# Row-tiled schedule for the first value-projection group (mv, g = 0) on the tensor engine

A Trainium2 kernel in raw Bass, reviewed for correctness before it was run.

## The reference

~~~python
import jax, jax.numpy as jnp
from jax import lax
import numpy as np
D_MODEL = 2048
BATCH = 1
SEQ = 256
DEPTH = 1
PLE_DIM = 256
EPS = 1e-6
CONV_CH = D_MODEL // 4
CONV_WIDTH = 31
GLA_HEADS = 4
GLA_DV = D_MODEL // 16
GLA_DK = GLA_DV // 2
GLA_GATE_RANK = 16
GLA_TAU = 16.0
GLA_CHUNK = 64
MOBA_HEADS = 8
MOBA_HD = D_MODEL // 16
MOBA_BLOCK = 256
MOBA_TOPK = 3
MOBA_Q_CHUNK = 64
N_BRANCH = 3
FFN_DIM = ((8 * D_MODEL // 3 + 255) // 256) * 256
FFN_CONV_WIDTH = 3
IN_SIZES = (2 * CONV_CH,
            GLA_HEADS * GLA_DK,
            GLA_HEADS * GLA_DK,
            GLA_HEADS * GLA_DV,
            GLA_HEADS * GLA_DV,
            GLA_GATE_RANK,
            MOBA_HEADS * MOBA_HD,
            MOBA_HEADS * MOBA_HD,
            MOBA_HEADS * MOBA_HD)
IN_COLS = sum(IN_SIZES)
kernel_name = "hybrid_conformer_gla_moba_block"
def rms_norm(x, g):
    xf = x.astype(jnp.float32)
    y = xf * lax.rsqrt(jnp.mean(xf * xf, axis=-1, keepdims=True) + EPS)
    return (y * g.astype(jnp.float32)).astype(x.dtype)
def layer_norm(x, g, b):
    xf = x.astype(jnp.float32)
    mu = jnp.mean(xf, axis=-1, keepdims=True)
    xc = xf - mu
    y = xc * lax.rsqrt(jnp.mean(xc * xc, axis=-1, keepdims=True) + EPS)
    return (y * g.astype(jnp.float32) + b.astype(jnp.float32)).astype(x.dtype)
def causal_dwconv(x, w):
    k_w = w.shape[0]
    s = x.shape[1]
    xp = jnp.pad(x, ((0, 0), (k_w - 1, 0), (0, 0)))
    out = xp[:, k_w - 1:k_w - 1 + s] * w[k_w - 1]
    for j in range(k_w - 1):
        out = out + xp[:, j:j + s] * w[j]
    return out
def conformer_conv_branch(z_glu, conv_w, conv_b, ln_g, ln_b, w_o):
    val, gate = jnp.split(z_glu, 2, axis=-1)
    a = val * jax.nn.sigmoid(gate)
    a = causal_dwconv(a, conv_w) + conv_b
    a = jax.nn.silu(layer_norm(a, ln_g, ln_b))
    return a @ w_o
def gla_branch(q, k, v, r, a_low, w_a2, b_a, norm_g, w_o):
    b_sz, s, _ = q.shape
    n_c = s // GLA_CHUNK
    q = q.reshape(b_sz, s, GLA_HEADS, GLA_DK) * (GLA_DK ** -0.5)
    k = k.reshape(b_sz, s, GLA_HEADS, GLA_DK)
    v = v.reshape(b_sz, s, GLA_HEADS, GLA_DV)
    log_a = jax.nn.log_sigmoid((a_low @ w_a2 + b_a).astype(jnp.float32)) / GLA_TAU
    log_a = log_a.reshape(b_sz, s, GLA_HEADS, GLA_DK)
    def to_chunks(t):
        return t.reshape(b_sz, n_c, GLA_CHUNK, GLA_HEADS, -1).transpose(1, 0, 3, 2, 4).astype(jnp.float32)
    tri = jnp.tril(jnp.ones((GLA_CHUNK, GLA_CHUNK), dtype=bool))
    def step(state, xs):
        qc, kc, vc, lac = xs
        bc = jnp.cumsum(lac, axis=2)
        inter = jnp.einsum('bhtd,bhde->bhte', qc * jnp.exp(bc), state)
        diff = bc[:, :, :, None, :] - bc[:, :, None, :, :]
        decay = jnp.exp(jnp.where(tri[None, None, :, :, None], diff, -jnp.inf))
        attn = jnp.einsum('bhtd,bhsd,bhtsd->bhts', qc, kc, decay)
        intra = jnp.einsum('bhts,bhse->bhte', attn, vc)
        b_last = bc[:, :, -1, :]
        k_dec = kc * jnp.exp(b_last[:, :, None, :] - bc)
        state = state * jnp.exp(b_last)[..., None] + jnp.einsum('bhsd,bhse->bhde', k_dec, vc)
        return state, inter + intra
    state0 = jnp.zeros((b_sz, GLA_HEADS, GLA_DK, GLA_DV), jnp.float32)
    _, o = lax.scan(step, state0, (to_chunks(q), to_chunks(k), to_chunks(v), to_chunks(log_a)))
    o = o.transpose(1, 0, 3, 2, 4).reshape(b_sz, s, GLA_HEADS, GLA_DV).astype(v.dtype)
    o = rms_norm(o, norm_g) * jax.nn.silu(r.reshape(b_sz, s, GLA_HEADS, GLA_DV))
    return o.reshape(b_sz, s, GLA_HEADS * GLA_DV) @ w_o
def moba_branch(q, k, v, q_norm_g, k_norm_g, w_o):
    b_sz, s, _ = q.shape
    q = rms_norm(q.reshape(b_sz, s, MOBA_HEADS, MOBA_HD), q_norm_g).transpose(0, 2, 1, 3)
    k = rms_norm(k.reshape(b_sz, s, MOBA_HEADS, MOBA_HD), k_norm_g).transpose(0, 2, 1, 3)
    v = v.reshape(b_sz, s, MOBA_HEADS, MOBA_HD).transpose(0, 2, 1, 3)
    s_pad = -(-s // MOBA_BLOCK) * MOBA_BLOCK
    pad = ((0, 0), (0, 0), (0, s_pad - s), (0, 0))
    q, k, v = jnp.pad(q, pad), jnp.pad(k, pad), jnp.pad(v, pad)
    n_blk = s_pad // MOBA_BLOCK
    top_k = min(MOBA_TOPK, n_blk)
    kb = k.reshape(b_sz, MOBA_HEADS, n_blk, MOBA_BLOCK, MOBA_HD)
    vb = v.reshape(b_sz, MOBA_HEADS, n_blk, MOBA_BLOCK, MOBA_HD)
    k_mean = jnp.mean(kb.astype(jnp.float32), axis=3)
    n_q = s_pad // MOBA_Q_CHUNK
    q_chunks = q.reshape(b_sz, MOBA_HEADS, n_q, MOBA_Q_CHUNK, MOBA_HD).transpose(2, 0, 1, 3, 4)
    b_idx = jnp.arange(b_sz)[:, None, None, None]
    h_idx = jnp.arange(MOBA_HEADS)[None, :, None, None]
    scale = MOBA_HD ** -0.5
    def chunk(args):
        c, qc = args
        q_pos = c * MOBA_Q_CHUNK + jnp.arange(MOBA_Q_CHUNK)
        q_blk = q_pos // MOBA_BLOCK
        blk_s = jnp.einsum('bhqd,bhnd->bhqn', qc.astype(jnp.float32), k_mean)
        past = jnp.arange(n_blk)[None, :] < q_blk[:, None]
        blk_s = jnp.where(past, blk_s, -jnp.inf)
        top_val, top_idx = lax.top_k(blk_s, top_k)
        sel_ok = jnp.isfinite(top_val)
        k_sel = kb[b_idx, h_idx, top_idx]
        v_sel = vb[b_idx, h_idx, top_idx]
        s_sel = jnp.einsum('bhqd,bhqjkd->bhqjk', qc, k_sel).astype(jnp.float32) * scale
        s_sel = jnp.where(sel_ok[..., None], s_sel, -jnp.inf)
        s_sel = s_sel.reshape(b_sz, MOBA_HEADS, MOBA_Q_CHUNK, top_k * MOBA_BLOCK)
        own_start = (c * MOBA_Q_CHUNK // MOBA_BLOCK) * MOBA_BLOCK
        k_own = lax.dynamic_slice_in_dim(k, own_start, MOBA_BLOCK, axis=2)
        v_own = lax.dynamic_slice_in_dim(v, own_start, MOBA_BLOCK, axis=2)
        s_own = jnp.einsum('bhqd,bhkd->bhqk', qc, k_own).astype(jnp.float32) * scale
        k_pos = own_start + jnp.arange(MOBA_BLOCK)
        s_own = jnp.where(k_pos[None, :] <= q_pos[:, None], s_own, -jnp.inf)
        probs = jax.nn.softmax(jnp.concatenate([s_sel, s_own], axis=-1), axis=-1).astype(v.dtype)
        p_sel = probs[..., :top_k * MOBA_BLOCK].reshape(b_sz, MOBA_HEADS, MOBA_Q_CHUNK, top_k, MOBA_BLOCK)
        p_own = probs[..., top_k * MOBA_BLOCK:]
        return (jnp.einsum('bhqjk,bhqjkd->bhqd', p_sel, v_sel)
                + jnp.einsum('bhqk,bhkd->bhqd', p_own, v_own))
    o = lax.map(chunk, (jnp.arange(n_q), q_chunks))
    o = o.transpose(1, 0, 3, 2, 4).reshape(b_sz, s_pad, MOBA_HEADS * MOBA_HD)[:, :s]
    return o @ w_o
def setup_inputs(seed: int = 0) -> dict:
    key = jax.random.key(seed)
    ks = jax.random.split(key, 32)
    L, D, F = DEPTH, D_MODEL, FFN_DIM
    def w(k, shape, fan_in):
        return jax.random.normal(k, shape, jnp.float32) * (fan_in ** -0.5)
    def gain(k, shape):
        return 1.0 + 0.05 * jax.random.normal(k, shape, jnp.float32)
    def bias(k, shape):
        return 0.01 * jax.random.normal(k, shape, jnp.float32)
    return {
        "x": jax.random.normal(ks[0], (BATCH, SEQ, D), jnp.float32),
        "p": jax.random.normal(ks[1], (DEPTH, BATCH, SEQ, PLE_DIM), jnp.float32),
        "norm_mix_g": gain(ks[2], (L, D)),
        "w_in": w(ks[3], (L, D, IN_COLS), D),
        "conv_w": w(ks[4], (L, CONV_WIDTH, CONV_CH), CONV_WIDTH),
        "conv_b": bias(ks[5], (L, CONV_CH)),
        "conv_ln_g": gain(ks[6], (L, CONV_CH)),
        "conv_ln_b": bias(ks[7], (L, CONV_CH)),
        "w_conv_out": w(ks[8], (L, CONV_CH, D), CONV_CH),
        "gla_w_a2": w(ks[9], (L, GLA_GATE_RANK, GLA_HEADS * GLA_DK), GLA_GATE_RANK),
        "gla_b_a": bias(ks[10], (L, GLA_HEADS * GLA_DK)),
        "gla_norm_g": gain(ks[11], (L, GLA_DV)),
        "w_gla_out": w(ks[12], (L, GLA_HEADS * GLA_DV, D), GLA_HEADS * GLA_DV),
        "moba_q_norm_g": gain(ks[13], (L, MOBA_HD)),
        "moba_k_norm_g": gain(ks[14], (L, MOBA_HD)),
        "w_moba_out": w(ks[15], (L, MOBA_HEADS * MOBA_HD, D), MOBA_HEADS * MOBA_HD),
        "w_gate": w(ks[16], (L, D, N_BRANCH * D), D),
        "b_gate": bias(ks[17], (L, N_BRANCH * D)),
        "w_out": w(ks[18], (L, D, D), D),
        "norm_ffn_g": gain(ks[19], (L, D)),
        "w_up": w(ks[20], (L, D, 2 * F), D),
        "ffn_conv_w": w(ks[21], (L, FFN_CONV_WIDTH, 2 * F), FFN_CONV_WIDTH),
        "w_down": w(ks[22], (L, F, D), F),
        "norm_ple_g": gain(ks[23], (L, D)),
        "w_ple_gate": w(ks[24], (L, D, D), D),
        "w_ple": w(ks[25], (L, PLE_DIM, D), PLE_DIM),
    }
def reference(x, p, norm_mix_g, w_in, conv_w, conv_b, conv_ln_g, conv_ln_b, w_conv_out,
              gla_w_a2, gla_b_a, gla_norm_g, w_gla_out, moba_q_norm_g, moba_k_norm_g, w_moba_out,
              w_gate, b_gate, w_out, norm_ffn_g, w_up, ffn_conv_w, w_down,
              norm_ple_g, w_ple_gate, w_ple):
    b_sz, s, d = x.shape
    offsets = np.cumsum(IN_SIZES)[:-1].tolist()
    for i in range(DEPTH):
        h = rms_norm(x, norm_mix_g[i])
        z = h @ w_in[i]
        z_glu, gq, gk, gv, gr, ga, mq, mk, mv = jnp.split(z, offsets, axis=-1)
        y_a = conformer_conv_branch(z_glu, conv_w[i], conv_b[i], conv_ln_g[i], conv_ln_b[i], w_conv_out[i])
        y_b = gla_branch(gq, gk, gv, gr, ga, gla_w_a2[i], gla_b_a[i], gla_norm_g[i], w_gla_out[i])
        y_c = moba_branch(mq, mk, mv, moba_q_norm_g[i], moba_k_norm_g[i], w_moba_out[i])
        gates = jax.nn.sigmoid(h @ w_gate[i] + b_gate[i]).reshape(b_sz, s, N_BRANCH, d)
        merged = gates[:, :, 0] * y_a + gates[:, :, 1] * y_b + gates[:, :, 2] * y_c
        x = x + merged @ w_out[i]
        h = rms_norm(x, norm_ffn_g[i])
        u = causal_dwconv(h @ w_up[i], ffn_conv_w[i])
        u_g, u_v = jnp.split(u, 2, axis=-1)
        x = x + (jax.nn.silu(u_g) * u_v) @ w_down[i]
        g = jax.nn.sigmoid(rms_norm(x, norm_ple_g[i]) @ w_ple_gate[i])
        x = x + g * (p[i] @ w_ple[i])
    return x
_drawn_inputs = setup_inputs
def setup_inputs(seed=0):
    import zlib
    import numpy as np
    out = dict(_drawn_inputs(seed))
    spreads = {}
    factors = {'conv_b': 8.0,
     'conv_ln_g': 3.001,
     'conv_ln_b': 27.555,
     'gla_b_a': 22.222,
     'gla_norm_g': 3.374,
     'moba_q_norm_g': 8.0,
     'moba_k_norm_g': 8.0,
     'b_gate': 8.0,
     'norm_ple_g': 26.56}
    for name, (base, spread) in spreads.items():
        noise = np.random.default_rng([zlib.crc32(name.encode()), seed]).standard_normal(out[name].shape)
        drawn = base * np.exp(spread * noise) if base else spread * noise
        out[name] = __import__('jax').numpy.asarray(drawn.astype(out[name].dtype))
    for name, factor in factors.items():
        out[name] = (out[name] * factor).astype(out[name].dtype)
    return out
~~~

## The kernel before

This version passed the check below.

Parts that the change does not touch are left out, as marked.

~~~python
import numpy as np
import concourse.bass as bass
from concourse import mybir
F32 = mybir.dt.float32
F32R = mybir.dt.float32r
ALU = mybir.AluOpType
ACT = mybir.ActivationFunctionType
AX_X = mybir.AxisListType.X
P = 128
D = 2048
S = 256
TT = S // P
KD = D // P
EPS = 1e-6
CONV_CH = D // 4
TAPS = 31
GLA_HEADS, GLA_DK, GLA_DV, GLA_RANK, GLA_TAU, GLA_CHUNK = 4, 64, 128, 16, 16.0, 64
HEADS, HD = 8, 128
PLE = 256
FFN = 5632
FT = FFN // P
FFN_TAPS = 3
RING = 4
W = 512
CH = 1024
QD = 4
C_VAL, C_GATE, C_QK, C_GV, C_GR, C_GA, C_MQ, C_MK, C_MV = 0, 512, 1024, 1536, 2048, 2560, 2576, 3600, 4624
GROUPS = []
# ... lines 29 to 45 left out
PLEG = DOWN2 + 4 * K2 // 2
END = PLEG + 32
GROUP_AT = {}
# ... lines 49 to 51 left out
FIRST = {(name, g): c0 for name, g, c0, _ in GROUPS}
LAST = {(name, g): c0 + k - 1 for name, g, c0, k in GROUPS}
NUMBER = {(name, g): n for n, (name, g, _, _) in enumerate(GROUPS)}
N_STRAIGHT = len(GROUPS)
PAR = 10
GLU = 19
DECAY = 28
SILU_R = LAST["gr", 0] + 5
CONV_LN = 57
GLA = 70
MOBA = FIRST["yB", 0]
U_H = 0
U_A = U_H + 8
U_B = U_A + 1
U_C = U_B + 1
U_P = U_C + HEADS
U_M = U_P + 1
U_X1 = U_M + 4
U_F = U_X1 + 4
U_X2 = U_F + PAIRS1 + PAIRS2
R_MIX, R_CB, R_LG, R_LB, R_GLA, R_Q, R_K, R_FFN, R_PLE, R_ALL = 0, 16, 20, 24, 28, 29, 30, 31, 47, 63
START = 8
STAT_CONV = 8
MASKED = -1e30
def trunk(nc, x, p, norm_mix_g, w_in, conv_w, conv_b, conv_ln_g, conv_ln_b, w_conv_out,
# ... lines 77 to 79 left out
    KB = 1024
# ... lines 81 to 112 left out
    def ar(name, shape, kb, dtype=F32):
        return at(name, shape, dtype, arena + int(kb * KB))
    junk = ar("junk", [P, 4 * TT, W], 48)
    pst = ar("pst", [P, 6, P], 32)
# ... lines 117 to 127 left out
    mk = ar("mk", [P, HEADS, S], 40)
    mv = ar("mv", [P, TT, HEADS * HD], 48)
    gqk = ar("gqk", [P, 4 * S], 56)
    gv = ar("gv", [P, TT, W], 60)
    gr = ar("gr", [P, QD, S], 64)
    bc = ar("bc", [P, 2 * S], 68)
    ex = ar("ex", [P, 2 * S], 70)
    lqk = ar("lqk", [P, 4 * S], 72)
    alow = ar("alow", [GLA_RANK, S], 72)
    wa2 = ar("wa2", [GLA_RANK, S], 73)
    brow = ar("brow", [1, S], 74)
    att = ar("att", [P, 3 * GLA_HEADS, P], 76)
    tmpg = ar("tmpg", [P, QD * S], 82)
    gt = ar("gt", [P, TT, W], 86)
    ktok = ar("ktok", [P, TT, W], 48)
    o_hi = ar("o_hi", [P, QD, S], 68, F32R)
    o_lo = ar("o_lo", [P, QD, S], 72, F32R)
    c_hi = ar("c_hi", [P, HEADS, S], 56, F32R)
    c_lo = ar("c_lo", [P, HEADS, S], 64, F32R)
    sc = ar("sc", [P, 2, 3 * P], 82)
    pT = ar("pT", [P, 2, 3 * P], 78)
    m_hi = ar("m_hi", [P, KD, S], 32, F32R)
    m_lo = ar("m_lo", [P, KD, S], 48, F32R)
    p_hi = ar("p_hi", [P, 2, S], 64, F32R)
    p_lo = ar("p_lo", [P, 2, S], 66, F32R)
    ptok = ar("ptok", [P, TT, PLE], 76)
    sqx = ar("sqx", [P, TT, W], 0)
    upg = ar("upg", [P, QD, 2 + S], 0)
    upv = ar("upv", [P, QD, 2 + S], 4.25)
    cg = ar("cg", [P, QD, S], 8.5)
    cv = ar("cv", [P, QD, S], 12.5)
    tg = ar("tg", [P, QD, S], 16.5)
    f_hi = ar("f_hi", [P, K1, S], 20.5, F32R)
    f_lo = ar("f_lo", [P, K1, S], 44.5, F32R)
    ple = ar("ple", [P, TT, D], 68.5)
    gt2 = ar("gt2", [P, TT, W], 8.5)
    fin = ar("fin", [P, 2, TT, W], 36.5)
    psum = nc.alloc_psum_tensor("psum", [P, 8, 512], F32)
    acc = [psum[:, b:b + 2, :].rearrange("p b (j s) -> p (b j) s", j=2) for b in (0, 6)]
    fa = psum[:, 2:4, :]
    fb = psum[:, 4:6, :]
    wide = [psum[:, QD * i:QD * i + QD, :] for i in range(2)]
    def flat(t):
        return t[:].rearrange("p a b -> p (a b)")
    def sem(name):
        return nc.alloc_semaphore(name)
    chunk_landed = [sem(f"chunk_landed{i}") for i in range(RING)]
    chunk_high, chunk_split, chunk_used = sem("chunk_high"), sem("chunk_split"), sem("chunk_used")
    taken = [sem("taken0"), sem("taken1")]
    unit_full, unit_high, unit_split = sem("unit_full"), sem("unit_high"), sem("unit_split")
    x_landed = [sem(f"x_landed{q}") for q in range(4)]
    x_first, first_high, first_split = sem("x_first"), sem("first_high"), sem("first_split")
    gain_landed, par_landed, p_landed = sem("gain_landed"), sem("par_landed"), sem("p_landed")
    out_landed = [sem("out_landed0"), sem("out_landed1")]
    consts = sem("consts")
    ms_ready, rs_ready = sem("ms_ready"), sem("rs_ready")
    gain_turned, gain_ready, par_turned, par_ready = (
        sem(n) for n in ("gain_turned", "gain_ready", "par_turned", "par_ready"))
    ssq_ready = sem("ssq_ready")
    xq_turned = sem("xq_turned")
    rx_ready = sem("rx_ready")
    glu_ready, glu_turned, glu_taken = sem("glu_ready"), sem("glu_turned"), sem("glu_taken")
    gqk_turned, gqk_ready = sem("gqk_turned"), sem("gqk_ready")
    gr_ready, gr_turned, gr_taken = sem("gr_ready"), sem("gr_turned"), sem("gr_taken")
    rs_spread, rb_ready = sem("rs_spread"), sem("rb_ready")
    act_step, dve_step, pool_step = sem("act_step"), sem("dve_step"), sem("pool_step")
    la_sums, la_abs, la_exp, la_ready = sem("la_sums"), sem("la_abs"), sem("la_exp"), sem("la_ready")
    bc_sums, bc_ready = sem("bc_sums"), sem("bc_ready")
    conv_ready, mean_sums, xc_ready, xcsq_ready, var_sums, yh_ready, ytanh_ready = (
        sem(n) for n in ("conv_ready", "mean_sums", "xc_ready", "xcsq_ready", "var_sums", "yh_ready", "ytanh_ready"))
    xcsq_folded = sem("xcsq_folded")
    norm_sums, k_scaled, qk_turned, qk_taken = (sem(n) for n in ("norm_sums", "k_scaled", "qk_turned", "qk_taken"))
    exps_wanted, exps_ready, level_ready, level_sums, att_ready = (
        sem(n) for n in ("exps_wanted", "exps_ready", "level_ready", "level_sums", "att_ready"))
    gla_o, gla_osq, gla_oss, gla_r = sem("gla_o"), sem("gla_osq"), sem("gla_oss"), sem("gla_r")
    sc_sums, sc_ready, sc_exp, pr_ready, pr_turned, pT_ready, pv_sums = (
        sem(n) for n in ("sc_sums", "sc_ready", "sc_exp", "pr_ready", "pr_turned", "pT_ready", "pv_sums"))
    gate_ready, gate_merged = sem("gate_ready"), sem("gate_merged")
    bias_landed = [sem("bias_landed0"), sem("bias_landed1")]
    m_turned = sem("m_turned")
    p_turned = sem("p_turned")
    x_turned = sem("x_turned")
    tap_ready, cg_ready, tg_ready = sem("tap_ready"), sem("cg_ready"), sem("tg_ready")
    r2_ready, pg_ready, out_ready = sem("r2_ready"), sem("pg_ready"), sem("out_ready")
    tile0_sums, tile_gate = sem("tile0_sums"), sem("tile_gate")
    cv_ready = sem("cv_ready")
    rB_taken, low_sums, up_scaled = sem("rB_taken"), sem("low_sums"), sem("up_scaled")
    def filled(u):
        return u + 1 - U_A
    def unit_dst(u):
        if u == U_A:
            return a_hi[:], a_lo[:], 4
        if u == U_B:
            return o_hi[:], o_lo[:], 4
        if u < U_P:
            return c_hi[:, u - U_C:u - U_C + 1, :], c_lo[:, u - U_C:u - U_C + 1, :], 1
        if u == U_P:
            return p_hi[:], p_lo[:], 2
        if u < U_X1:
            k = 4 * (u - U_M)
            return m_hi[:, k:k + 4, :], m_lo[:, k:k + 4, :], 4
        raise AssertionError(u)
    def tokens(a):
        return a[:].rearrange("p (t j) s -> p t (j s)", t=TT)
    def turned(g):
        return (fa if g % 2 == 0 else fb)[:].rearrange("p b (j s) -> p (b j) s", j=2)
    def wait_taken(eng, n):
        eng.wait_ge(taken[n % 2], n // 2 + 1)
# ... lines 236 to 239 left out
    NG_PLEG = NG_DOWN2 + 4
# ... lines 241 to 248 left out
    def _(sp):
        def chunk(c, src, k, i=None, step=0):
            if i is not None:
                sp.wait_ge(chunk_split, i * step + (c - RING + 1))
            elif c >= RING:
                sp.wait_ge(chunk_split, c - RING + 1)
            sp.dma_start(raw[:, c % RING, :].rearrange("p (k n) -> p k n", k=k),
                         src.rearrange("(k p) n -> p k n", p=P)).then_inc(chunk_landed[c % RING], 16)
        wi, wg = w_in[0], w_gate[0]
        cols = {"val": C_VAL, "gate": C_GATE, "qk": C_QK, "gv": C_GV, "gr": C_GR, "mq": C_MQ,
                "mk": C_MK, "mq2": C_MQ + W, "mk2": C_MK + W}
        for name, g, c0, n in GROUPS:
            if name == "gB" and g == 1:
                sp.wait_ge(chunk_used, FIRST["gB", 0])
                sp.dma_start(ptok[:], p[0, 0].rearrange("(t p) n -> p t n", p=P)).then_inc(p_landed, 16)
            if name in ("gA", "gB", "gC"):
# ... lines 265 to 289 left out
        def up(c0, pairs, pair0):
            with sp.Fori(0, pairs) as i:
                for part in range(2):
                    for j in range(8):
                        chunk(c0 + 8 * part + j,
                              w_up[0][j * 256:(j + 1) * 256, bass.ds(i * W + (part * FFN + pair0 * W), W)],
                              2, i, 16)
        def down(c0, kt, kt0):
            n = kt // 2
            with sp.Fori(0, 2) as i:
# ... lines 300 to 321 left out
    def _(pool):
# ... lines 323 to 360 left out
        for i in range(7):
            half = 1 << i
            v = masks[:, i, :].rearrange("p (b l) -> p b l", l=half)
            pool.wait_ge(pool_step, n)
            nc.gpsimd.affine_select(out=v, in_=v, compare_op=ALU.is_ge, fill=0.0, base=0,
                                    pattern=[[-2 * half, P // (2 * half)], [0, half]],
                                    channel_multiplier=1).then_inc(pool_step, 1)
            n += 1
            pool.wait_ge(pool_step, n)
            nc.gpsimd.affine_select(out=v, in_=v, compare_op=ALU.is_ge, fill=0.0, base=half - 1,
                                    pattern=[[2 * half, P // (2 * half)], [0, half]],
                                    channel_multiplier=-1).then_inc(pool_step if i < 6 else consts, 1)
            n += 1
        rsqrt(1, TT)
        for k, (cols, first) in enumerate(((8, 0), (8, 0), (TT, STAT_CONV), (8, 0), (8, 0), (8, 0), (TT, 0), (TT, 0))):
            rsqrt(2 + k, cols, first)
    @block.tensor
    def _(pe):
        def products(dst, stat_hi, stat_lo, mov_hi, mov_lo, first, last):
            nc.tensor.matmul(dst, stat_hi, mov_hi, start=first, stop=False, skip_group_check=True)
            nc.tensor.matmul(dst, stat_hi, mov_lo, start=False, stop=False, skip_group_check=True)
            return nc.tensor.matmul(dst, stat_lo, mov_hi, start=False, stop=last, skip_group_check=True)
        def wide_chunk(c, part, kt, first, last, i, step):
            pe.wait_ge(chunk_split, i * step + (c + 1))
            tiles = [(k, j, slice(k * W + j * P, k * W + (j + 1) * P)) for k in range(2) for j in range(QD)]
            for k, j, w in tiles:
                nc.tensor.matmul(wide[part][:, j, :], w_hi[:, c % RING, w], h_both[:, kt + k, :, :].rearrange("p h s -> p (h s)"),
                                 start=first and k == 0, stop=False, skip_group_check=True)
            for k, j, w in tiles:
                mm = nc.tensor.matmul(wide[part][:, j, S:2 * S], w_lo[:, c % RING, w], h_hi[:, kt + k, :],
                                      start=False, stop=last and k == 1, skip_group_check=True)
            mm.then_inc(chunk_used, 1)
        def token_chunk(c, s, a_h, a_l, kt, first, last, i=None, step=0):
            pe.wait_ge(chunk_split, c + 1 if i is None else i * step + (c + 1))
            dst = flat(acc[s])
            for t in range(TT):
                for k in range(2):
                    o = dst[:, t * W:(t + 1) * W]
                    w = slice(k * W, (k + 1) * W)
                    sh, sl = a_h[:, kt + k, t * P:(t + 1) * P], a_l[:, kt + k, t * P:(t + 1) * P]
                    nc.tensor.matmul(o, sh, w_hi[:, c % RING, w], start=first and k == 0, stop=False, skip_group_check=True)
                    nc.tensor.matmul(o, sh, w_lo[:, c % RING, w], start=False, stop=False, skip_group_check=True)
                    mm = nc.tensor.matmul(o, sl, w_hi[:, c % RING, w], start=False, stop=last and k == 1, skip_group_check=True)
                if c == END - 1 and t < TT - 1:
                    mm.then_inc(tile0_sums, 1)
            mm.then_inc(chunk_used, 1)
        def column_sums(dst, src, n, k):
            for j in range(k):
                mm = nc.tensor.matmul(dst, ones[:], src[:, j, :n], start=j == 0, stop=j == k - 1, skip_group_check=True)
            return mm
        def turn_qk(k):
            if k:
                pe.wait_ge(qk_taken, k)
            else:
                pe.wait_ge(gr_taken, 1)
            if k % 2 == 0:
                wait_taken(pe, NUMBER[("mq", "mq2")[k // 2], 0])
            else:
                pe.wait_ge(k_scaled, k // 2 + 1)
            src = (gt, ktok)[k % 2]
            dst = turned(0)
            for j in range(QD):
                for t in range(TT):
                    mm = nc.tensor.transpose(dst[:, j, t * P:(t + 1) * P], src[:, t, j * P:(j + 1) * P], ident[:])
            mm.then_inc(qk_turned, 1)
        def token_sums(dst, src):
            for j in range(QD):
                for t in range(TT):
                    mm = nc.tensor.matmul(dst[:, 2 * j + t:2 * j + t + 1], src[:, j, t * P:(t + 1) * P], ones[:, 0:1],
                                          start=True, stop=True, skip_group_check=True)
            return mm
        def token_total(dst, src):
            for t in range(TT):
                mm = nc.tensor.matmul(dst[:, t:t + 1], src[:, t * P:(t + 1) * P], ones[:, 0:1],
                                      start=True, stop=True, skip_group_check=True)
            return mm
        def spread(n, dst, k, first=0):
            pe.wait_ge(rs_ready, n)
            for j in range(k):
                for t in range(TT):
                    i_ = 2 * j + t
                    mm = nc.tensor.matmul(dst[:, i_ * P:(i_ + 1) * P], ms[:, first + i_:first + i_ + 1].broadcast_to([P, P]), ident[:],
                                          start=True, stop=True, skip_group_check=True)
            mm.then_inc(rs_spread, 1)
        fa_flat = fa[:].rearrange("p b n -> p (b n)")
        fb_flat = fb[:].rearrange("p b n -> p (b n)")
        pe.wait_ge(consts, 1)
        pe.wait_ge(gain_landed, 16)
        nc.tensor.transpose(acc[0][:, 0, 0:KD], pst[0:KD, 5, :], ident[0:KD, 0:KD]).then_inc(gain_turned, 1)
        def turn_tokens(dst, src, at=0, blocks=range(QD)):
            for j in blocks:
                for t in range(TT):
                    mm = nc.tensor.transpose(dst[:, j, t * P:(t + 1) * P], src[:, t, at + j * P:at + (j + 1) * P], ident[:])
            return mm
        def turn_input(q):
            pe.wait_ge(x_landed[q], 16)
# ... lines 457 to 459 left out
        def first_chunk():
            pe.wait_ge(unit_split, U_H + 1)
            for k in range(2):
                pe.wait_ge((first_split, chunk_split)[k], 1)
                for t in range(TT):
                    o = flat(acc[0])[:, t * W:(t + 1) * W]
                    w = slice(k * W, (k + 1) * W)
                    sh, sl = h_hi[:, k, t * P:(t + 1) * P], h_lo[:, k, t * P:(t + 1) * P]
                    nc.tensor.matmul(o, sh, w_hi[:, 0, w], start=k == 0, stop=False, skip_group_check=True)
                    nc.tensor.matmul(o, sh, w_lo[:, 0, w], start=False, stop=False, skip_group_check=True)
                    mm = nc.tensor.matmul(o, sl, w_hi[:, 0, w], start=False, stop=False, skip_group_check=True)
                if k == 0:
                    pe.wait_ge(x_landed[0], 16)
                    turn_tokens(turned(0), xtok, 0, (2, 3)).then_inc(xq_turned, 1)
            mm.then_inc(chunk_used, 1)
        pe.wait_ge(x_first, 16)
        turn_tokens(turned(0), xtok, 0, (0, 1)).then_inc(xq_turned, 1)
        levels = {GLA: 0}
        levels.update({GLA + 5 + 4 * n: n for n in range(1, 9)})
        def gla_level(n):
            if n == 0:
                pe.wait_ge(gqk_ready, 1)
                pe.wait_ge(yh_ready, 1)
                q, k = gqk[:, 0:2 * S], gqk[:, 2 * S:4 * S]
            else:
                pe.wait_ge(level_ready, n)
                q, k = lqk[:, 0:2 * S], lqk[:, 2 * S:4 * S]
            for hp in range(2):
                if n < 8:
                    for t in range(TT):
                        for half in range(2):
                            r = slice(64 * half, 64 * half + 64)
                            w = slice(hp * S + t * P, hp * S + (t + 1) * P)
                            m, tokens = 2 * hp + t, q[r, w]
                            if n:
                                tokens = tokens.rearrange("p (b two l) -> p b two l", two=2, l=1 << (n - 1))[:, :, 1, :]
                            cols = P // 2 if n else P
                            mm = nc.tensor.matmul(fb[:, half, m * cols:(m + 1) * cols], k[r, w], tokens,
                                                  start=True, stop=True, skip_group_check=True)
                else:
                    for half in range(2):
                        r = slice(64 * half, 64 * half + 64)
                        mm = nc.tensor.matmul(fb[:, half, hp * P:(hp + 1) * P], k[r, hp * S:hp * S + P],
                                              q[r, hp * S + P:hp * S + S], start=True, stop=True, skip_group_check=True)
            mm.then_inc(level_sums, 1)
        def scores(h):
# ... lines 506 to 509 left out
            if h >= 2:
                pe.wait_ge(sc_ready, h - 1)
            nc.tensor.matmul(fa[:, h % 2, P:3 * P], mq[:, h, P:S], mk[:, h, :], start=True, stop=True, skip_group_check=True)
            nc.tensor.matmul(fa[:, h % 2, 0:P], mq[:, h, 0:P], mk[:, h, 0:P], start=True, stop=True,
                             skip_group_check=True).then_inc(sc_sums, 1)
        def turn_probs(h):
            pe.wait_ge(pr_ready, h + 1)
# ... lines 517 to 519 left out
                mm = nc.tensor.transpose(fb[:, 0, b * P:(b + 1) * P], sc[:, h % 2, b * P:(b + 1) * P], ident[:])
            mm.then_inc(pr_turned, 1)
        def probs_v(h):
            pe.wait_ge(pT_ready, h + 1)
            if h == 0:
                for n in (0, 1):
                    wait_taken(pe, NUMBER["mv", n])
            else:
                pe.wait_ge(unit_full, filled(U_C + h - 1))
            nc.tensor.matmul(fb[:, 1, 0:S], mv[:, 0, h * HD:(h + 1) * HD], pT[:, h % 2, 0:S], start=True, stop=False, skip_group_check=True)
            nc.tensor.matmul(fb[:, 1, P:S], mv[:, 1, h * HD:(h + 1) * HD], pT[:, h % 2, S:S + P], start=False, stop=True,
                             skip_group_check=True).then_inc(pv_sums, 1)
        def turn_x(g, number, busy):
            wait_taken(pe, number)
            if busy is not None:
                pe.wait_ge(unit_split, busy)
            for j in range(QD):
                for t in range(TT):
                    k = QD * g + j
                    mm = nc.tensor.transpose(turned(g)[:, j, t * P:(t + 1) * P], xtok[:, t, k * P:(k + 1) * P], ident[:])
            mm.then_inc(x_turned, 1)
        def turn_m(g):
            pe.wait_ge(unit_full, filled(U_M + g))
            if g >= 2:
                pe.wait_ge(unit_split, U_M + g - 1)
            src = tokens(full[:, (U_M + g) % 2, :, :])
            for j in range(QD):
                for t in range(TT):
                    mm = nc.tensor.transpose(turned(g)[:, j, t * P:(t + 1) * P], src[:, t, j * P:(j + 1) * P], ident[:])
            mm.then_inc(m_turned, 1)
        for c in range(UP1):
            name, g, j, n, number = GROUP_AT[c]
            s = number % 2
            if j == 0:
                if c == 0:
                    pe.wait_ge(gain_ready, 1)
                if number >= 2:
                    wait_taken(pe, number - 2)
            first, last = j == 0, j == n - 1
            if name in ("val", "gate", "qk", "gv", "gr", "mq", "mk", "mq2", "mk2", "mv", "gA", "gB", "gC"):
                if c == 0:
                    first_chunk()
                else:
                    if c < START:
                        pe.wait_ge(unit_split, U_H + c + 1)
                    token_chunk(c, s, h_hi, h_lo, 2 * j, first, last)
            elif name == "alow":
                pe.wait_ge(chunk_split, c + 1)
                for k in range(8):
                    w = slice(k * P, (k + 1) * P)
                    mm = products(acc[s][:, 0, :], w_hi[:, c % RING, w], w_lo[:, c % RING, w], h_hi[:, 8 * j + k, :],
                                  h_lo[:, 8 * j + k, :], first and k == 0, last and k == 7)
                mm.then_inc(chunk_used, 1)
            elif name == "yA":
                pe.wait_ge(unit_split, U_A + 1)
                token_chunk(c, s, a_hi, a_lo, 2 * j, first, last)
            elif name == "yB":
                pe.wait_ge(unit_split, U_B + 1)
                token_chunk(c, s, o_hi, o_lo, 2 * j, first, last)
            elif name == "yC":
                pe.wait_ge(unit_split, U_C + 2 * j + 2)
                token_chunk(c, s, c_hi, c_lo, 2 * j, first, last)
            elif name == "wout":
                pe.wait_ge(unit_split, U_M + j // 2 + 1)
                token_chunk(c, s, m_hi, m_lo, 2 * j, first, last)
            elif name == "ple":
                token_chunk(c, s, p_hi, p_lo, 0, True, True)
            if c in (0, 2, 4):
                turn_input(c // 2 + 1)
            if c == GLU - 2:
                pe.wait_ge(glu_ready, 1)
                turn_tokens(turned(0), tokens(val)).then_inc(glu_turned, 1)
            if c == GLU + 1:
                pe.wait_ge(par_ready, 1)
                spread(1, fb[:, 1, :], 1)
            if c == LAST["qk", 0] + 3:
                wait_taken(pe, NUMBER["qk", 0])
                pe.wait_ge(glu_taken, 1)
                turn_tokens(turned(0), gqk[:].rearrange("p (t n) -> p t n", t=TT)).then_inc(gqk_turned, 1)
            if c == LAST["gr", 0] + 5:
                pe.wait_ge(gr_ready, 1)
                pe.wait_ge(gqk_ready, 1)
                turn_tokens(turned(0), tokens(gr)).then_inc(gr_turned, 1)
            if c == PAR:
                pe.wait_ge(par_landed, 16 * par_dmas)
                for b, n_rows in enumerate((R_ALL, TAPS * QD, 2 * FT, 2 * FT, 2 * FT)):
                    mm = nc.tensor.transpose(fb_flat[:, b * P:b * P + n_rows], pst[0:n_rows, b, :], ident[0:n_rows, 0:n_rows])
                mm.then_inc(par_turned, 1)
            if c == DECAY:
                wait_taken(pe, NUMBER["alow", 0])
                pe.wait_ge(par_ready, 1)
                for t in range(TT):
                    nc.tensor.matmul(fb[:, t, 0:S], alow[:, t * P:(t + 1) * P], wa2[:], start=True, stop=False, skip_group_check=True)
                    mm = nc.tensor.matmul(fb[:, t, 0:S], ones[0:1, :], brow[:], start=False, stop=True, skip_group_check=True)
                mm.then_inc(la_sums, 1)
            if c == DECAY + 8:
                pe.wait_ge(la_ready, 1)
                pe.wait_ge(consts, 2)
                for hp in range(2):
                    for t in range(TT):
                        mm = nc.tensor.matmul(fb[:, 0, hp * S + t * P:hp * S + (t + 1) * P],
                                              ex[:, t * S + hp * P:t * S + (hp + 1) * P], tri[:], start=True, stop=True, skip_group_check=True)
                mm.then_inc(bc_sums, 1)
            if c == CONV_LN:
# ... lines 624 to 629 left out
            if c == CONV_LN + 8:
                spread(4, fb[:, 1, :], 1, STAT_CONV)
            for k, name_ in enumerate(("mq", "mk", "mq2", "mk2")):
                if c == LAST[name_, 0] + (5, 8)[k % 2]:
                    turn_qk(k)
            if c in levels:
                gla_level(levels[c])
            if c == GLA + 42:
                pe.wait_ge(att_ready, 1)
                pe.wait_ge(qk_taken, 4)
                for h in range(GLA_HEADS):
                    a = 2 * (h % 2) + h // 2
                    o = slice((h % 2) * S, (h % 2) * S + S)
                    nc.tensor.matmul(fa[:, h // 2, o], gv[:, 0, h * P:(h + 1) * P], att[:, 2 * a:8 + a + 1:8 - a, :],
                                     start=h % 2 == 0, stop=False, skip_group_check=True)
                    mm = nc.tensor.matmul(fa[:, h // 2, o.start + P:o.stop], gv[:, 1, h * P:(h + 1) * P], att[:, 2 * a + 1, :],
                                          start=False, stop=True, skip_group_check=True)
# ... lines 647 to 666 left out
            for q in range(4):
                if c == LAST["gC", q] + 2:
                    turn_m(q)
                if c == LAST["wout", q] + 1:
                    turn_x(q, NUMBER["wout", q], U_X1 + q - 1 if q >= 2 else None)
        def pair(c0, group0, i, opening):
            for part in range(2):
                if opening and part == 1:
# ... lines 675 to 718 left out
    def _(act):
        A = nc.scalar
# ... lines 721 to 724 left out
        def high(c, i=None, step=0):
            highs[0] = c + 1 if i is None else i * step + (c + 1)
            if i is None:
                act.wait_ge(chunk_landed[c % RING], 16 * (c // RING + 1))
                if c >= RING:
                    act.wait_ge(chunk_used, c - RING + 1)
            else:
                act.wait_ge(chunk_landed[c % RING], i * (16 * step // RING) + 16 * (c // RING + 1))
                act.wait_ge(chunk_used, i * step + (c - RING + 1))
            A.copy(w_hi[:, c % RING, :], raw[:, c % RING, :]).then_inc(chunk_high, 1)
        def unit_to_high(u, src, dst, need=None):
            act.wait_ge(unit_full, filled(u) if need is None else need)
            A.copy(dst, src).then_inc(unit_high, 1)
        def unit(u):
# ... lines 739 to 743 left out
        for c in range(START):
            q = c // 2
            if c:
                high(c)
            act.wait_ge(xq_turned, q + 2 if c else 1)
            for k in (2 * c, 2 * c + 1):
                last = A.mul(h_hi[:, k, :], turned(q)[:, k % QD, :], par[:, R_MIX + k:R_MIX + k + 1])
            last.then_inc(unit_high, 1)
            if c == 0:
                act.wait_ge(chunk_landed[0], 16)
                A.copy(w_hi[:, 0, 0:W], raw[:, 0, 0:W]).then_inc(first_high, 1)
                A.copy(w_hi[:, 0, W:2 * W], raw[:, 0, W:2 * W]).then_inc(chunk_high, 1)
            if c % 2:
                act.wait_ge(x_landed[q], 16)
# ... lines 758 to 775 left out
        def take(number, dst, src, scale=None):
            if scale is None:
                return A.copy(dst, src).then_inc(taken[number % 2], 1)
            return A.mul(dst, src, scale).then_inc(taken[number % 2], 1)
        def take_scaled(number, dst, col):
            src = tokens(acc[number % 2])
# ... lines 782 to 788 left out
        for c in range(START, UP1 + 12):
# ... lines 790 to 793 left out
            if e in GROUP_AT and e == LAST[GROUP_AT[e][:2]] and not (GROUP_AT[e][0] == "ple" and e == c - RING):
# ... lines 795 to 797 left out
                if name == "ple":
                    act.wait_ge(chunk_used, e + 1)
                if name == "val":
                    act.wait_ge(rx_ready, 1)
# ... lines 802 to 819 left out
                elif name == "mv":
                    if g == 0:
                        act.wait_ge(qk_turned, 4)
                    take_scaled(number, mv[:, :, g * W:(g + 1) * W], 0).then_inc(taken[number % 2], 1)
                elif name == "yA":
                    take(number, merged[:, :, g * W:(g + 1) * W], tokens(a), 0.5)
# ... lines 826 to 922 left out
        def low_part(k, dst, i, used):
            act.wait_ge(chunk_used, used)
            earlier()
            A.copy(dst[:, :, 2:], wide[k][:, :, S:2 * S]).then_inc(low_sums, 1)
# ... lines 927 to 932 left out
        def up(c0, pairs, group0, pair0, u0):
            with act.Fori(0, pairs) as i:
# ... lines 935 to 952 left out
                for k in range(23, 28):
                    high(c0 + k, i, 16)
        def down(c0, kt):
            n = kt // 2
            with act.Fori(0, 2) as i:
# ... lines 958 to 963 left out
        for c in range(DOWN2 + 12, END + 4):
# ... lines 965 to 975 left out
            for g in range(3):
                if c == PLEG + 8 * g + (13 if g == 0 else 11):
                    number = NG_PLEG + g
                    act.wait_ge(chunk_used, PLEG + 8 * g + 8)
                    act.wait_ge(r2_ready, 1)
                    if g:
# ... lines 982 to 987 left out
        for t in range(TT):
            if t == 0:
                act.wait_ge(tile0_sums, 1)
            else:
                act.wait_ge(chunk_used, END)
            A.activation(gt2[:, t, :], flat(acc[(NG_PLEG + 3) % 2])[:, t * W:(t + 1) * W], ACT.Tanh,
                         scale=small[:, 14 - t:15 - t]).then_inc(tile_gate, 1)
    @block.vector
    def _(dve):
        V = nc.vector
# ... lines 998 to 1004 left out
        def earlier():
            dve.wait_ge(chunk_split, splits[0])
        def split(c, i=None, step=0):
            splits[0] = c + 1 if i is None else i * step + (c + 1)
            dve.wait_ge(chunk_high, c + 1 if i is None else i * step + (c + 1))
            V.tensor_tensor(w_lo[:, c % RING, :], raw[:, c % RING, :], w_hi[:, c % RING, :].bitcast(F32),
                            ALU.subtract).then_inc(chunk_split, 1)
        def unit(u):
            hi, lo, n = unit_dst(u)
# ... lines 1014 to 1019 left out
        dve.wait_ge(gain_turned, 1)
        V.tensor_copy(par[:, 0:KD], acc[0][:, 0, 0:KD]).then_inc(gain_ready, 1)
        def first_half(w, high_done, split_done):
            dve.wait_ge(high_done, 1)
            V.tensor_tensor(w_lo[:, 0, w], raw[:, 0, w], w_hi[:, 0, w].bitcast(F32), ALU.subtract).then_inc(split_done, 1)
        for c in range(START):
            if c:
# ... lines 1027 to 1035 left out
        def x_add(g, last_chunk, number):
            dve.wait_ge(chunk_used, last_chunk + 1)
            v = xtok[:, :, g * W:(g + 1) * W]
            V.tensor_tensor(v, v, tokens(acc[number % 2]), ALU.add).then_inc(taken[number % 2], 1)
        def x_low(g, u, gain):
            dve.wait_ge(unit_high, u + 1)
# ... lines 1042 to 1046 left out
        def gate_sum(k, last_chunk, number):
            dve.wait_ge(chunk_used, last_chunk + 1)
            dve.wait_ge(bias_landed[k % 2], 16 * (k // 2 + 1))
            for t in range(TT):
# ... lines 1051 to 1134 left out
        for c in range(START, UP1 + 12):
# ... lines 1136 to 1161 left out
            if c == LAST["alow", 0] + RING:
                earlier()
                dve.wait_ge(rb_ready, 1)
                dve.wait_ge(chunk_used, LAST["alow", 0] + 1)
                V.tensor_tensor(alow[:], acc[NUMBER["alow", 0] % 2][0:GLA_RANK, 0, :], rB[0:GLA_RANK, :],
                                ALU.mult).then_inc(taken[NUMBER["alow", 0] % 2], 1)
# ... lines 1168 to 1349 left out
        def up(c0, pairs, group0, pair0, u0, d0):
            with dve.Fori(0, pairs) as i:
# ... lines 1352 to 1362 left out
                def conv2(src, dst, col, count, done):
# ... lines 1364 to 1367 left out
                    last.then_inc(done, 1)
                dve.wait_ge(chunk_split, i * 16 + (c0 + 12))
                scaled(0, upg, i, i * 2 + (2 * pair0 + 1), i + (group0 // 2 + 1))
                split(c0 + 12, i, 16)
# ... lines 1372 to 1401 left out
        with dve.Fori(0, 2) as i:
            for k in range(12, 12 + 2 * n):
                split(DOWN1 + k, i, 2 * n)
                for half in range(2):
                    if k == half * n + n + 3:
                        earlier()
                        dve.wait_ge(chunk_used, i * (2 * n) + (DOWN1 + half * n + n))
                        v = xtok[:, :, bass.ds(i * 2 * W + half * W, W)]
                        V.tensor_tensor(v, v, tokens(acc[half]), ALU.add).then_inc(taken[half], 1)
        d0 = up(UP2, PAIRS2, NG_UP2, PAIRS1, U_F + PAIRS1, d0)
        steps[0] = d0
# ... lines 1413 to 1451 left out
_INS = ["x", "p", "norm_mix_g", "w_in", "conv_w", "conv_b", "conv_ln_g", "conv_ln_b", "w_conv_out",
# ... lines 1453 to 1455 left out
def kernel(**inputs):
# ... lines 1457 to 1460 left out
    for name in _INS:
        a = np.ascontiguousarray(inputs[name])
        arrays[f"in_{name}"] = a
        args.append(nc.dram_tensor(f"in_{name}", a.shape, mybir.dt.from_np(a.dtype), kind="ExternalInput").ap())
    out = nc.dram_tensor("out_0", (1, S, D), F32, kind="ExternalOutput").ap()
# ... lines 1466 to 1469 left out
~~~

## The change

The eight chunks of the first MoBA value group are no longer run only as full 128-row matmuls. Most terms of the high/low split product are cut into two 64-row halves. While the upper rows work on one token tile, the lower rows work on the other, each into its own PSUM bank, and then the halves trade banks. A semaphore orders the trade, and the token order alternates between chunks so that no second trade is needed at a chunk boundary.

~~~diff
--- before.py
+++ after.py
@@ -175,8 +175,9 @@
     chunk_high, chunk_split, chunk_used = sem("chunk_high"), sem("chunk_split"), sem("chunk_used")
     taken = [sem("taken0"), sem("taken1")]
     unit_full, unit_high, unit_split = sem("unit_full"), sem("unit_high"), sem("unit_split")
     x_landed = [sem(f"x_landed{q}") for q in range(4)]
+    halves_swapped = sem("halves_swapped")
     x_first, first_high, first_split = sem("x_first"), sem("first_high"), sem("first_split")
     gain_landed, par_landed, p_landed = sem("gain_landed"), sem("par_landed"), sem("p_landed")
     out_landed = [sem("out_landed0"), sem("out_landed1")]
     consts = sem("consts")
@@ -403,8 +404,35 @@
                     mm = nc.tensor.matmul(o, sl, w_hi[:, c % RING, w], start=False, stop=last and k == 1, skip_group_check=True)
                 if c == END - 1 and t < TT - 1:
                     mm.then_inc(tile0_sums, 1)
             mm.then_inc(chunk_used, 1)
+        def half_chunk(c, s, j, kt, first, last):
+            pe.wait_ge(chunk_split, c + 1)
+            dst = flat(acc[s])
+            upper, lower = slice(0, 64), slice(64, P)
+            def terms(t, r):
+                for k in range(2):
+                    w = slice(k * W, (k + 1) * W)
+                    sh, sl = h_hi[r, kt + k, t * P:(t + 1) * P], h_lo[r, kt + k, t * P:(t + 1) * P]
+                    yield k, sh, w_hi[r, c % RING, w]
+                    yield k, sh, w_lo[r, c % RING, w]
+                    if k == 0:
+                        yield k, sl, w_hi[r, c % RING, w]
+            def whole(t, stop):
+                return nc.tensor.matmul(dst[:, t * W:(t + 1) * W], h_lo[:, kt + 1, t * P:(t + 1) * P], w_hi[:, c % RING, W:2 * W],
+                                        start=False, stop=stop, skip_group_check=True)
+            order = (0, 1) if j % 2 == 0 else (1, 0)
+            for half, turn in enumerate(order):
+                if half:
+                    pe.wait_ge(halves_swapped, j + 1)
+                for i, pair in enumerate(zip(terms(turn, upper), terms(1 - turn, lower))):
+                    for t, (k, stat, mov) in zip((turn, 1 - turn), pair):
+                        mm = nc.tensor.matmul(dst[:, t * W:(t + 1) * W], stat, mov, start=first and half == 0 and i == 0, stop=False,
+                                              skip_group_check=True)
+                if half == 0:
+                    mm.then_inc(halves_swapped, 1)
+                mm = whole(turn, last)
+            mm.then_inc(chunk_used, 1)
         def column_sums(dst, src, n, k):
             for j in range(k):
                 mm = nc.tensor.matmul(dst, ones[:], src[:, j, :n], start=j == 0, stop=j == k - 1, skip_group_check=True)
             return mm
@@ -561,9 +589,12 @@
                     first_chunk()
                 else:
                     if c < START:
                         pe.wait_ge(unit_split, U_H + c + 1)
-                    token_chunk(c, s, h_hi, h_lo, 2 * j, first, last)
+                    if name == "mv" and g == 0:
+                        half_chunk(c, s, j, 2 * j, first, last)
+                    else:
+                        token_chunk(c, s, h_hi, h_lo, 2 * j, first, last)
             elif name == "alow":
                 pe.wait_ge(chunk_split, c + 1)
                 for k in range(8):
                     w = slice(k * P, (k + 1) * P)
~~~

## The check

The check is the build for the chip, then a run in the instruction-level simulator with its race detector on. The run must end, and the outputs must be finite and agree with the reference within bounds. The ways it can end:

A. it passes
B. a data race: two accesses to the same memory (SBUF, PSUM or DRAM) that nothing orders, a PSUM bank conflict among them
C. a semaphore race: a wait that different increments can meet, or an increment or clear that is not ordered with a wait and can change what the wait sees
D. deadlock or hang: instructions wait on each other for ever, whether the build finds the cycle, the simulator stops, or the run times out
E. NaN or inf turns up in an output or on the way
F. wrong values: finite, but they differ from the reference by more than the check allows
G. a read of memory that was never written or still holds another tile's data, or an access out of bounds
H. the build refuses the kernel: no space, an operand or instruction that the hardware rules do not allow, or a check of the builder such as low-precision accumulation
I. the chip stops the program with an error

## The review, before the run

**PSUM banks under row tiling (highest risk).** The Trainium skill's PSUM page says that two row tiles of one tiling mode must not write one bank and quadrant at the same time. `dst = flat(acc[s])` is 1024 fp32 columns, so token tiles 0 and 1 occupy separate 2 KiB banks, here b0 and b1.

Chunk j = 0 has order (0, 1):
- Half 0 sends upper→b0 and lower→b1, five times each. The last lower matmul carries `then_inc(halves_swapped, 1)`. `whole(0)` then writes b0.
- Half 1 waits for `j + 1`, then sends upper→b1 and lower→b0, then `whole(1)`.

For b1, the earlier writer is the lower tile and the later one is the upper tile. The increment sits on the last lower matmul, so the wait covers it.

For b0, the upper tile precedes the lower tile. `whole(0)` lies between them and uses all 128 rows, so it shares rows with both. The matmul carrying the increment is also issued after the last upper one, and matmuls complete in program order.

Chunk j = 1 has order (1, 0), so it opens with upper→b1 and lower→b0, the assignment on which chunk 0 ended. No row tile changes bank at the boundary. Its own trade again has the semaphore for b0 and `whole(1)` for b1. Even chunks after odd ones mirror this.

**Least trusted place.** `whole(turn, last)` is issued after the increment, so no semaphore separates it from the following lower matmul into the same bank. The ordering rests on a full-height matmul sharing rows 64–127 with the lower tile, and on the two belonging to different tiling modes. A detector that keyed on a tile's start row alone would object.

**Semaphore counts.** `halves_swapped` rises once per chunk, only on PE, and is waited at j + 1 in the same chunk. The code is unrolled and runs once for g = 0. The incrementing matmul is ahead of the wait in the same queue, so there is no deadlock and no ambiguous increment.

**Terms.** `token_chunk` computes sh·w_hi, sh·w_lo and sl·w_hi for k = 0 and k = 1. The halves cover all three for k = 0 and the two sh terms for k = 1. `whole` covers the k = 1 sl·w_hi term through `h_lo[:, kt + 1, ...]` and `W:2 * W`. Each token tile receives upper, lower and whole exactly once. `zip((turn, 1 - turn), pair)` matches each stationary slice to its own bank.

**Accumulation flags.** `first and half == 0 and i == 0` gives exactly one start per bank, on the first matmul into it. M = 128 covers all quadrants. Every later write has start false.

In the last chunk (j = 7, order (1, 0)), `whole(1, True)` sets stop before half 1 adds five lower terms to b1. The skill's PSUM page says the last flag has no effect and leaves the written bits set. `skip_group_check=True` is passed, and the GLA output code already reads columns whose final matmul had stop false.

**Weight ring.** `chunk_used` is incremented on the final `whole`, which spans all rows and is last in order. The refill of w_hi and w_lo by ACT and DVE is therefore ordered after every read. `chunk_split` is awaited at c + 1, as before.

**Accumulator reuse.** `wait_taken(pe, number - 2)` still precedes the first matmul of the group. The evacuation of mv depends on `chunk_used`, as before.

**Interleaved PE work.** `gla_level` and `turn_qk` may fall between these chunks. They write fb and fa (banks 2–5), never acc.

**Operand rules.** Stationary and moving operands start on the same partition, 0 or 64. `gla_level` already uses 64-row tiles with its halves in separate banks, but on gqk and lqk, which are F32. Here the operands are the float32r halves, and no visible float32r matmul is shorter than 128 rows. A builder rule against that is possible. The column side stays at the full 128.

**Numerics.** Only the fp32 addition order changes.

**Semaphore budget.** One more on roughly a hundred, against the 256 on the core, of which some are reserved.

Chances: A 74%, B 11%, C 2%, D 2%, E 1%, F 4%, G 1%, H 4%, I 1%.

Forecast: A

## The result

The version passed the check. It also gave the right result on a Trainium2 chip.

## An earlier try

An earlier version of this change failed with a data race:

~~~text
PsumBankConflict: PSUM bank conflict (core 0): PE WRITE(psum) and the earlier PE WRITE(psum) both use PSUM bank 1, partitions 0-31, and nothing orders them: the earlier instruction is PE instruction #1034 and engine PE is only synchronized with PE instructions through #980. PSUM collision: two Tensor Engine matmuls from different row tiles (stationary operands at SBUF partitions 64 and 0, tiling mode 64x128) write the same PSUM bank quadrant (partitions 0-127 and 0-127) without ordering. The PE array runs different row tiles of one tiling mode concurrently; on trn2 this is NRT error 1004 (PSUM_COLLISION) at 4 or more fp32 columns per matmul and silently wrong sums at 1-2 columns. Order the two with a semaphore wait, or put them on different banks. (neuron-cc's scheduler fences such pairs, in a pass concourse does not run; Tile serializes the accesses to each PSUM bank.)
Prior Instruction I-2704 :  PE Matmult out=[dt.float32@psum_set+512:[[4096, 128], [1, 512]]] in=[dt.float32r@w_lo_51_set+264704:[[4096, 64], [1, 512]], dt.float32r@h_both_52_set+524928:[[8192, 64], [1, 128]]] start_tensor_calc=False stop_tensor_calc=False tile_size=(64, 128) tile_position=(64, 0) 
[cut]
~~~

From that version to this one:

~~~diff
--- before.py
+++ after.py
@@ -170,18 +170,19 @@
     def flat(t):
         return t[:].rearrange("p a b -> p (a b)")
     def sem(name):
         return nc.alloc_semaphore(name)
     chunk_landed = [sem(f"chunk_landed{i}") for i in range(RING)]
     chunk_high, chunk_split, chunk_used = sem("chunk_high"), sem("chunk_split"), sem("chunk_used")
     taken = [sem("taken0"), sem("taken1")]
     unit_full, unit_high, unit_split = sem("unit_full"), sem("unit_high"), sem("unit_split")
     x_landed = [sem(f"x_landed{q}") for q in range(4)]
+    halves_swapped = sem("halves_swapped")
     x_first, first_high, first_split = sem("x_first"), sem("first_high"), sem("first_split")
     gain_landed, par_landed, p_landed = sem("gain_landed"), sem("par_landed"), sem("p_landed")
     out_landed = [sem("out_landed0"), sem("out_landed1")]
     consts = sem("consts")
     ms_ready, rs_ready = sem("ms_ready"), sem("rs_ready")
     gain_turned, gain_ready, par_turned, par_ready = (
         sem(n) for n in ("gain_turned", "gain_ready", "par_turned", "par_ready"))
     ssq_ready = sem("ssq_ready")
     xq_turned = sem("xq_turned")
@@ -398,38 +399,43 @@
                     o = dst[:, t * W:(t + 1) * W]
                     w = slice(k * W, (k + 1) * W)
                     sh, sl = a_h[:, kt + k, t * P:(t + 1) * P], a_l[:, kt + k, t * P:(t + 1) * P]
                     nc.tensor.matmul(o, sh, w_hi[:, c % RING, w], start=first and k == 0, stop=False, skip_group_check=True)
                     nc.tensor.matmul(o, sh, w_lo[:, c % RING, w], start=False, stop=False, skip_group_check=True)
                     mm = nc.tensor.matmul(o, sl, w_hi[:, c % RING, w], start=False, stop=last and k == 1, skip_group_check=True)
                 if c == END - 1 and t < TT - 1:
                     mm.then_inc(tile0_sums, 1)
             mm.then_inc(chunk_used, 1)
-        def half_chunk(c, s, kt, first, last):
+        def half_chunk(c, s, j, kt, first, last):
             pe.wait_ge(chunk_split, c + 1)
             dst = flat(acc[s])
             upper, lower = slice(0, 64), slice(64, P)
             def terms(t, r):
                 for k in range(2):
                     w = slice(k * W, (k + 1) * W)
                     sh, sl = h_hi[r, kt + k, t * P:(t + 1) * P], h_lo[r, kt + k, t * P:(t + 1) * P]
                     yield k, sh, w_hi[r, c % RING, w]
                     yield k, sh, w_lo[r, c % RING, w]
                     if k == 0:
                         yield k, sl, w_hi[r, c % RING, w]
             def whole(t, stop):
                 return nc.tensor.matmul(dst[:, t * W:(t + 1) * W], h_lo[:, kt + 1, t * P:(t + 1) * P], w_hi[:, c % RING, W:2 * W],
                                         start=False, stop=stop, skip_group_check=True)
-            for turn in range(2):
+            order = (0, 1) if j % 2 == 0 else (1, 0)
+            for half, turn in enumerate(order):
+                if half:
+                    pe.wait_ge(halves_swapped, j + 1)
                 for i, pair in enumerate(zip(terms(turn, upper), terms(1 - turn, lower))):
                     for t, (k, stat, mov) in zip((turn, 1 - turn), pair):
-                        nc.tensor.matmul(dst[:, t * W:(t + 1) * W], stat, mov, start=first and turn == 0 and i == 0, stop=False,
-                                         skip_group_check=True)
+                        mm = nc.tensor.matmul(dst[:, t * W:(t + 1) * W], stat, mov, start=first and half == 0 and i == 0, stop=False,
+                                              skip_group_check=True)
+                if half == 0:
+                    mm.then_inc(halves_swapped, 1)
                 mm = whole(turn, last)
             mm.then_inc(chunk_used, 1)
         def column_sums(dst, src, n, k):
             for j in range(k):
                 mm = nc.tensor.matmul(dst, ones[:], src[:, j, :n], start=j == 0, stop=j == k - 1, skip_group_check=True)
             return mm
         def turn_qk(k):
             if k:
                 pe.wait_ge(qk_taken, k)
@@ -579,19 +585,19 @@
                     wait_taken(pe, number - 2)
             first, last = j == 0, j == n - 1
             if name in ("val", "gate", "qk", "gv", "gr", "mq", "mk", "mq2", "mk2", "mv", "gA", "gB", "gC"):
                 if c == 0:
                     first_chunk()
                 else:
                     if c < START:
                         pe.wait_ge(unit_split, U_H + c + 1)
                     if name == "mv" and g == 0:
-                        half_chunk(c, s, 2 * j, first, last)
+                        half_chunk(c, s, j, 2 * j, first, last)
                     else:
                         token_chunk(c, s, h_hi, h_lo, 2 * j, first, last)
             elif name == "alow":
                 pe.wait_ge(chunk_split, c + 1)
                 for k in range(8):
                     w = slice(k * P, (k + 1) * P)
                     mm = products(acc[s][:, 0, :], w_hi[:, c % RING, w], w_lo[:, c % RING, w], h_hi[:, 8 * j + k, :],
                                   h_lo[:, 8 * j + k, :], first and k == 0, last and k == 7)
                 mm.then_inc(chunk_used, 1)
~~~

## Which parts matter

Each of these was run through the same check:

- the change without its part at lines 565 to 565 (from `token_chunk(c, s, h_hi, h_lo, 2 * j, first, last)`) of the kernel before: passed the check

## Why

The riskiest place is the trade of banks between the two row halves. The Trainium skill's PSUM page says row tiles of one tiling mode must not write one bank and quadrant at the same time. The tool's message names bank 1, so this group's accumulator is `acc[0]`, banks 0 and 1.

In an even chunk, half 0 sends upper rows to bank 0 and lower rows to bank 1. Half 1 sends upper rows to bank 1 and lower rows to bank 0. Both banks change their row tile, so both need ordering.

The earlier try shows what happens without it. It named a prior matmul at `tile_position=(64, 0)` on bank 1 and a later one with its stationary operand at partition 0. In that version `lower` reaches token tile 1 only when `turn` is 0, and `upper` reaches it only when `turn` is 1. The crossing is therefore the step from one half to the next. `whole(0)`, a matmul of all 128 rows, was issued between the two on bank 0. The race detector did not count it as ordering the pair on bank 1.

Now `mm.then_inc(halves_swapped, 1)` sits on the last lower matmul of half 0, and `pe.wait_ge(halves_swapped, j + 1)` stands before half 1. The last upper matmul was issued just before that lower one. Matmuls complete in program order, so one increment covers both banks.

The count is exact: one increment per chunk, wait value j + 1, first chunk j = 0. A wait for j would be met by earlier chunks' increments, or by zero in the first chunk, and would not order this chunk's trade (not run).

The second place is the chunk boundary. Its opening wait, `pe.wait_ge(chunk_split, c + 1)`, leads back through `chunk_high` to `act.wait_ge(chunk_used, c - RING + 1)`. With RING = 4 that covers chunks up to c − 4, not the chunk just before.

`order = (0, 1) if j % 2 == 0 else (1, 0)` removes the need for an order there. An even chunk ends with upper on bank 1 and lower on bank 0, and the odd chunk opens the same way. A fixed order (0, 1) would swap both banks at the boundary, and that wait does not cover the chunk before. No run isolates that slip, since the earlier try had the fixed order and lacked the semaphore as well.

The sums stay right because each token tile receives five upper terms, five lower terms and one `whole`, which supplies the k = 1 low-by-high product. `start=first and half == 0 and i == 0` marks the first matmul into each bank and no other. In the last chunk `whole` sets `stop` before half 1 adds five more terms to that bank. The skill's PSUM page says the last flag has no observable effect.

The weight ring is safe because `chunk_used` rises on the final matmul of the chunk.

The evidence leaves some points open. `whole` is issued after the increment, and the next half's lower matmuls write the same bank with no semaphore between. The check accepted this. The message speaks of row tiles "of one tiling mode", which fits, but no run tests that reason alone.

The run with the part at line 565 left out only restores the call to `token_chunk`. `half_chunk` is then never called, so that pass says nothing about the ordering. The semaphore and the alternation were added together, so neither was tested by itself.

## On a chip

A simulator pass rests on its model of which row-tiled matmuls may overlap in the PE array, while the skill's PSUM page says a real collision gives error 1004 or silently wrong sums. Here that is answered for this kernel: the result states that it also gave the right values on a Trainium2 chip. Nothing shown says how many chip runs were made or whether the new schedule is faster.

## The review in hindsight

The forecast was right. The step that decided it was "The increment sits on the last lower matmul, so the wait covers it", together with the check that the next chunk opens on the assignment "on which chunk 0 ended". The earlier try failed at exactly the trade the review ranked first.

One argument leaned on a point that no run tests. The review said of odd chunks that the trade "has the semaphore for b0 and `whole(1)` for b1". The semaphore covers both banks, because the incrementing matmul is issued after the last upper one. `whole` was not needed for the ordering, and the earlier try does not settle whether it orders a pair on its own bank: a full-height matmul stood between the two halves there, and the crossing pair that was reported was on the other bank. The review did state the in-order completion argument for bank 0, which does not need `whole`.

The doubt about short float32r matmuls was open from the code alone. The earlier try's message shows such an instruction built with `tile_size=(64, 128)`.

## What to carry to other kernels

When a full-height matmul is cut into row tiles, list for each PSUM bank which row tile writes it, in issue order, and look for every change of row tile, at loop boundaries too. Put a semaphore, raised by the old tile's last matmul or a matmul issued after it, between the last write of the old tile and the first of the new one, or arrange the order so that no change occurs. Do not count on queue order, or on a full-height matmul to another bank issued in between: the earlier try had both and was refused. When a run leaves out a call site, check whether the new code still executes before reading its pass as evidence.
